# A change to a kernel

A Trainium2 kernel in Tile. Each change is traced through the code before it is run; then its result is given, and at the end why.

## The inputs

From the reference program:

~~~python
D_MODEL = 1024
BATCH = 1
SEQ = 256
DEPTH = 2
HEAD_DIM = 64
GRID_W = 64
Q_BLOCK = 128
EPS = 1e-6
NEG_BIG = -1e30
F_MIN = 1e-6
A_HEADS = 6
A_KV_HEADS = 2
ROPE_THETA = 10000.0
B_HEADS = 4
B_KEY_DIM = 64
B_CHUNK = 64
C_HEADS = 6
C_KV_HEADS = 2
C_BRANCHES = ((128, 1), (512, 4), (2048, 16))
D_FF = 2816
CONV_W = 3
A_W = A_HEADS * HEAD_DIM
B_W = B_HEADS * HEAD_DIM
B_K = B_HEADS * B_KEY_DIM
C_W = C_HEADS * HEAD_DIM
MIX_W = A_W + B_W + C_W
SPLITS = (A_W, A_KV_HEADS * HEAD_DIM, A_KV_HEADS * HEAD_DIM,
          B_K, B_K, B_K, B_W, B_W,
          C_W, C_KV_HEADS * HEAD_DIM, C_KV_HEADS * HEAD_DIM)
IN_W = sum(SPLITS)
CONV_CH = 512
CONV_K = 3
FOX_HEADS = 8
FOX_WIDTH = FOX_HEADS * HEAD_DIM
EVEN_IN = 3 * CONV_CH + 3 * FOX_WIDTH + FOX_HEADS
NSA_GROUPS = 4
NSA_HPG = 4
NSA_HEADS = NSA_GROUPS * NSA_HPG
NSA_WIDTH = NSA_HEADS * HEAD_DIM
NSA_KV = NSA_GROUPS * HEAD_DIM
CMP_LEN = 32
CMP_STRIDE = 16
SLC_LEN = 64
SLC_TOPN = 16
WINDOW = 512
SLC_QCHUNK = 16
def setup_inputs(seed=0):
    out = dict(first_inputs(seed))
    for name, value in second_inputs(seed + 1).items():
        if name != "x":
            out[name + "_2"] = value
    return out
def setup_inputs(seed=0):
    import zlib
    import numpy as np
    out = dict(_drawn_inputs(seed))
    spreads = {}
    factors = {'norm_g': 4.089,
     'a_q_norm': 8.0,
     'a_k_norm': 8.0,
     'b_out_norm': 8.0,
     'c_q_norm': 8.0,
     'c_k_norm': 8.0,
     'conv_b': 5.767,
     'ada_b_2': 5.015,
     'norm_g_2': 2.739,
     'even_q_g_2': 56.248,
     'even_k_g_2': 56.525,
     'odd_b_gate_2': 64.0,
     'odd_q_g_2': 47.817,
     'odd_k_g_2': 43.206,
     'odd_cmp_pos_2': 50.295,
     'rel_table_2': 26.28,
     'even_b_f_2': 30.912,
     'odd_cmp_w1_2': 3.312,
     'odd_cmp_w2_2': 2.738,
     'peer_w_q_2': 3.102,
     'peer_keys_2': 3.149,
     'peer_u_2': 3.807,
     'peer_v_2': 3.122}
    for name, (base, spread) in spreads.items():
        noise = np.random.default_rng([zlib.crc32(name.encode()), seed]).standard_normal(out[name].shape)
        drawn = base * np.exp(spread * noise) if base else spread * noise
        out[name] = jnp.asarray(drawn.astype(out[name].dtype))
    for name, factor in factors.items():
        out[name] = (out[name] * factor).astype(out[name].dtype)
    return out
~~~

## The kernel

This version passes the check below. Parts that the changes do not touch are left out, as marked.

~~~python
from contextlib import ExitStack
from itertools import chain
import math
import numpy as np
import concourse.bass as bass
import concourse.tile as tile
from concourse import mybir
from concourse.masks import make_identity
F32 = mybir.dt.float32
F32R = mybir.dt.float32r
BF16 = mybir.dt.bfloat16
I32 = mybir.dt.int32
# ... lines 13 to 15 left out
OP = mybir.AluOpType
AX = mybir.AxisListType
PSUM = bass.MemoryType.PSUM
S = 256
# ... lines 20 to 22 left out
NEG = -1e30
# ... lines 24 to 33 left out
SPINS = [0.8, 0.8, 0.7, 1.0]
# ... lines 35 to 104 left out
def _vectors(i):
    cols = []
    at = [0]
# ... lines 108 to 145 left out
def _constants():
# ... lines 147 to 190 left out
    oh = np.zeros((33, 384), np.float32)
# ... lines 192 to 198 left out
    nn = np.arange(15)[None, :]
# ... lines 200 to 237 left out
class Prog:
    def __init__(self, tc, A, out, first=0, last=8):
        self.tc, self.nc, self.A, self.out = tc, tc.nc, A, out
        self.first, self.last = first, last
# ... lines 242 to 247 left out
    def pool(self, name, bufs, space=None, side=None):
        kw = {}
        if space is not None:
            kw["space"] = space
        if side is not None:
            kw["side"] = side
        return self.tc.tile_pool(name=name, bufs=bufs, reuse_waits="tile", **kw)
    def vec(self, name, k=None):
        o, n = VEC[name]
        o -= self.vec0
        return self.vecs[:, o : o + n] if k is None else self.vecs[:, o + k : o + k + 1]
# ... lines 259 to 269 left out
    def beside(self, gens, spin):
        self.side += gens
        self.turn, self.spin = 0.0, spin
    def step(self):
# ... lines 274 to 278 left out
    def drain(self, pace=0.0):
        while self.side:
            n = len(self.side)
            self.step()
            self.background(pace)
            if len(self.side) == n:
                self.side.append(self.side.pop(0))
# ... lines 286 to 317 left out
    def psum(self, es, mm, mi, att):
        self.pn = getattr(self, "pn", 0) + 1
        if mm:
            self.mm = es.enter_context(self.pool(name=f"mm{self.pn}", bufs=mm, space=PSUM))
        if mi:
            self.mi = es.enter_context(self.pool(name=f"mi{self.pn}", bufs=mi, space=PSUM))
        if att:
            self.at = es.enter_context(self.pool(name=f"at{self.pn}", bufs=att, space=PSUM))
    def bank(self):
        return self.mm.tile([128, 512], F32, name="mm", tag="mm")
    def bank2(self):
        return self.bank().rearrange("p (a b)->p a b", a=2)
# ... lines 330 to 334 left out
    def mm3(self, ps, w, x, start, stop):
        nc = self.nc
        (wh, wl), (xh, xl) = w, x
        a = nc.tensor.matmul(ps, wh, xh, start=start, stop=False)
        nc.tensor.matmul(ps, wh, xl, start=False, stop=False)
        return a, nc.tensor.matmul(ps, wl, xh, start=False, stop=stop)
    def gemm(self, w, blocks, x, consume, kc=8, early=False):
        blocks = list(blocks)
        if early and self.pre is not None:
            n = min(EARLY, len(blocks))
            self.gemm_early(w, blocks[:n], consume)
            blocks = blocks[n:]
        for b in blocks:
            p = self.bank()[:, 0:S]
            self.gemm_block(p, w, b, x, kc)
            consume(b, p)
    def gemm_block(self, p, w, b, x, kc, first=True, last=True):
# ... lines 352 to 372 left out
    def gemm_v(self, w, hi, lo, V):
        nc = self.nc
        ps = [self.bank() for _ in range(2)]
        for i in range(4):
            raw = self.load(w[i].rearrange("p (k n)->p k n", n=512), [128, 2, 512])
            wh, wl = self.split(raw, [128, 2, 512])
            for q in range(2):
                k = 2 * i + q
                for tb in range(2):
                    t = slice(tb * 128, tb * 128 + 128)
                    self.mm3r(ps[tb], (hi[:, k, t], lo[:, k, t]), (wh[:, q, :], wl[:, q, :]), k == 0, k == 7)
            self.between()
        for tb in range(2):
            nc.scalar.copy(V[:, tb, :], ps[tb])
# ... lines 387 to 392 left out
        nc.scalar.activation(y, src, AF.Abs_reciprocal_sqrt, bias=self.eps[:P, 0:1], scale=inv_n)
# ... lines 394 to 400 left out
        self.nn = getattr(self, "nn", 0) + 1
# ... lines 402 to 430 left out
        ps = self.ssp.tile([128, 512], F32, name="ss", tag="ss")
# ... lines 432 to 437 left out
    def norm(self, l, which):
        nc = self.nc
        first = self.ahead is None
# ... lines 441 to 459 left out
    def residual(self, gate, nxt=None):
# ... lines 461 to 463 left out
        def consume(b, p):
# ... lines 465 to 479 left out
        ps = self.ssp.tile([128, 512], F32, name="ss", tag="ss")
        return ps[:nh, 0:S]
    def head_bc(self, rstd, nh, c):
        ps = self.mi.tile([128, 512], F32, name="mi", tag="mi")
        self.nc.tensor.matmul(ps[:, 0:S], self.selT[:nh, c, :], rstd, start=True, stop=True)
        return ps[:, 0:S]
    def probs_T(self, pool, P0, P1, causal):
        nc = self.nc
        pt = self.mi.tile([128, 2, S], F32, name="mi", tag="mi")
        T = pool.tile([128, 2, S], F32, name="PT", tag="PT", bufs=2)
# ... lines 490 to 500 left out
    def split_o(self, p, hi, lo, c):
        nc = self.nc
        nc.scalar.copy(hi[:, c, :], p)
        nc.vector.tensor_sub(lo[:, c, :], p, hi[:, c, :])
    def mixers(self, l):
        tc, nc, A = self.tc, self.nc, self.A
        self.norm(l, 0)
        with ExitStack() as es:
# ... lines 509 to 522 left out
            qg = big.tile([128, 8, S], F32, name="qg")
            V = big.tile([128, 2, 512], F32, name="V")
# ... lines 525 to 527 left out
            def consume(b, p):
                if b < 4:
                    nc.scalar.activation(f[:, b, :], p, AF.Sigmoid)
                elif b < 6:
                    for e in range(2):
                        h = 2 * (b - 4) + e
                        src = p[64 * e : 64 * e + 64, :]
# ... lines 535 to 548 left out
            oh, ol = self.pair(0)
            def attend(mixer):
                q0 = 4 * mixer
                vo = 384 * mixer
# ... lines 553 to 566 left out
                for c in range(3):
                    o = self.at.tile([128, S], F32, name="o", tag="o")
                    for hf in range(2):
                        yield
                        off = 64 * hf
                        h = 3 * hf + c
                        qT = qg[off : off + 64, q0 + c, :]
                        kT = qg[off : off + 64, q0 + 3, :]
                        sp = self.at.tile([128, 2, S], F32, name="s", tag="s", bufs=2)
                        Pm = wk.tile([128, 2, S], F32, name="P", tag="P")
                        st = wk.tile([128, 8], F32, name="st", tag="st")
                        for qb in range(2):
                            nc.tensor.matmul(sp[:, qb, :], qT[:, qb * 128 : qb * 128 + 128], kT, start=True, stop=True)
                        if mixer == 0:
                            nc.vector.tensor_reduce(out=st[:, 0:2], in_=sp, op=OP.max, axis=AX.X)
                            nc.vector.tensor_scalar(out=st[:, 2:4], in0=st[:, 0:2], scalar1=-0.125, scalar2=None, op0=OP.mult)
                            for qb in range(2):
                                nc.scalar.activation(Pm[:, qb, :], sp[:, qb, :], AF.Exp, bias=st[:, 2 + qb : 3 + qb],
                                                     scale=0.125, accum_out=st[:, 4 + qb : 5 + qb])
                        else:
                            for qb in range(2):
                                nc.vector.tensor_tensor_reduce(
                                    out=Pm[:, qb, :], in0=sp[:, qb, :], in1=dil[:, h, 128 - 128 * qb : 384 - 128 * qb],
                                    scale=1.0, scalar=NEG, op0=OP.add, op1=OP.max, accum_out=st[:, qb : qb + 1])
                            nc.vector.tensor_scalar(out=st[:, 2:4], in0=st[:, 0:2], scalar1=-1.0, scalar2=None, op0=OP.mult)
                            for qb in range(2):
                                nc.scalar.activation(Pm[:, qb, :], Pm[:, qb, :], AF.Exp, bias=st[:, 2 + qb : 3 + qb],
                                                     accum_out=st[:, 4 + qb : 5 + qb])
# ... lines 595 to 598 left out
                        T = self.probs_T(wk, Pm[:, 0, :], Pm[:, 1, :], False)
# ... lines 600 to 610 left out
            self.drain(DRAIN[l])
            gate = self.mod_part(l, 2)
            self.gemm(A[f"wout{l}"], range(8), (oh, ol), self.residual(gate, (l, 1) if self.last > 2 * l + 1 else None))
    def hgrn(self, l, big, wk, f, q, g, V, lev, oh, ol, after):
# ... lines 615 to 634 left out
        at = big.tile([128, 2, 4, S], F32, name="attn")
# ... lines 636 to 642 left out
                ps = self.mi.tile([128, 4, 128], F32, name="mi", tag="mi")
# ... lines 644 to 673 left out
                    ps = self.mi.tile([128, 4, 128], F32, name="mi", tag="mi")
# ... lines 675 to 680 left out
        for c in range(2):
            o = self.mi.tile([128, 512], F32, name="mi", tag="mi")[:, 0:S]
            for e in range(2):
                h = 2 * c + e
                for sb in range(2):
                    nc.tensor.matmul(o[64 * e : 64 * e + 64, :], V[:, sb, 128 + 64 * h : 192 + 64 * h], at[:, sb, h, :],
# ... lines 687 to 690 left out
            nc.vector.scalar_tensor_tensor(out=oc[:, c, :], in0=o, scalar=self.vec(f"bog{l}"), in1=g[:, c, :],
                                           op0=OP.mult, op1=OP.mult)
        rstd = self.rsqrt(wk, ss, 8, S, 1.0 / 64, "Kt")
        for c in range(2):
            bc = self.head_bc(rstd, 8, c)
            nc.vector.tensor_mul(oc[:, c, :], oc[:, c, :], bc)
            nc.scalar.copy(oh[:, 6 + c, :], oc[:, c, :])
            nc.vector.tensor_sub(ol[:, 6 + c, :], oc[:, c, :], oh[:, 6 + c, :])
    def ffn(self, l):
        tc, nc, A = self.tc, self.nc, self.A
        self.norm(l, 1)
        with ExitStack() as es:
            big = es.enter_context(self.pool(name=f"ffn{l}", bufs=1))
            wk = es.enter_context(self.pool(name=f"fwk{l}", bufs=2))
            acp = es.enter_context(self.pool(name=f"acc{l}", bufs=1, space=PSUM))
            ah = big.tile([128, NFF - NROW, S], F32R, name="ah")
            al = big.tile([128, NFF - NROW, S], F32R, name="al")
            cw = [self.vec(f"cw{l}{k}") for k in range(3)]
            cb = self.vec(f"cb{l}")
# ... lines 710 to 713 left out
            def consume(b, p):
# ... lines 715 to 717 left out
                nc.scalar.activation(y, p, AF.Identity, scale=cw[1][:, k : k + 1], bias=cb[:, k : k + 1])
                nc.vector.scalar_tensor_tensor(out=y[:, 1:S], in0=p[:, 0 : S - 1], scalar=cw[0][:, k : k + 1],
                                               in1=y[:, 1:S], op0=OP.mult, op1=OP.add)
                nc.vector.scalar_tensor_tensor(out=y[:, 0 : S - 1], in0=p[:, 1:S], scalar=cw[2][:, k : k + 1],
                                               in1=y[:, 0 : S - 1], op0=OP.mult, op1=OP.add)
                ys[e] = y
                if e == 1:
# ... lines 725 to 733 left out
                    nc.scalar.copy(h, y)
# ... lines 735 to 737 left out
            def down(j):
# ... lines 739 to 741 left out
                for k in range(8):
                    a, _ = self.mm3(accs[k], (w[0][:, k, :], w[1][:, k, :]), rows[j], j == 0 and k % 2 == 0, False)
# ... lines 744 to 747 left out
            self.gemm(A[f"wup{l}"], range(2 * NFF), self.h, consume, early=True)
            gate = self.mod_part(l, 5)
            add = self.residual(gate, (l + 1, 0) if l + 1 < self.last / 2 else None)
            for b in range(8):
                self.gemm_block(accs[b], A[f"wdn{l}"], b, (ah, al), NFF - NROW, first=False, last=b % 2 == 1)
                if b % 2 == 1:
                    add(b - 1, accs[b - 1])
                    add(b, accs[b])
    def even(self):
        tc, nc, A = self.tc, self.nc, self.A
        l = 2
        self.norm(l, 0)
        with ExitStack() as es:
            big = es.enter_context(self.pool(name="ev", bufs=1))
            wk = es.enter_context(self.pool(name="evw", bufs=2))
# ... lines 763 to 767 left out
            qg = big.tile([128, 8, S], F32, name="qg")
            V = big.tile([128, 2, 512], F32, name="V")
            oh, ol = self.pair(0)
            qs = big.tile([128, 1], F32, name="qs")
            nc.vector.tensor_scalar(out=qs, in0=self.vec("eqg"), scalar1=0.125, scalar2=None, op0=OP.mult)
            ss = self.head_ss(16)
            cu = {}
            def consume(b, p):
                if b < 8:
                    sq = wk.tile([128, S], F32, name="hsq", tag="hsq")
                    nc.scalar.activation(sq, p, AF.Square)
                    nc.scalar.activation(qg[:, b, :], p, AF.Copy, scale=(qs if b < 4 else self.vec("ekg")))
                    nc.tensor.matmul(ss, self.sel[:, b, 0:16], sq, start=(b == 0), stop=(b == 7))
                    return
                j, k = divmod(b - 8, 3)
                if k == 0:
                    u = wk.tile([128, S + 2], F32, name="cu", tag="cu")
                    nc.vector.memset(u[:, 0:2], 0.0)
                    nc.scalar.copy(u[:, 2:], p)
                    cu[0] = u
                elif k == 1:
# ... lines 789 to 791 left out
                    w = [self.vec(f"ecw{i}")[:, j : j + 1] for i in range(3)]
                    nc.scalar.activation(y, u[:, 2 : S + 2], AF.Copy, scale=w[2])
                    nc.vector.scalar_tensor_tensor(out=y, in0=u[:, 1 : S + 1], scalar=w[1], in1=y, op0=OP.mult, op1=OP.add)
                    nc.vector.scalar_tensor_tensor(out=y, in0=u[:, 0:S], scalar=w[0], in1=y, op0=OP.mult, op1=OP.add)
                    cu[1] = y
                else:
                    y = cu[1]
                    nc.vector.tensor_mul(y, y, p)
                    nc.scalar.copy(oh[:, j, :], y)
                    nc.vector.tensor_sub(ol[:, j, :], y, oh[:, j, :])
            def attend():
                rstd = self.rsqrt(big, ss, 16, S, 1.0 / 64, "rsh")
                for c in (4, 0, 5, 1, 6, 2, 7, 3):
                    bc = self.head_bc(rstd, 16, c)
                    nc.vector.tensor_mul(qg[:, c, :], qg[:, c, :], bc)
                for c in range(4):
                    o = self.at.tile([128, S], F32, name="o", tag="o")
                    for hf in range(2):
                        yield
                        off = 64 * hf
                        h = 2 * c + hf
                        qT = qg[off : off + 64, c, :]
                        kT = qg[off : off + 64, 4 + c, :]
                        sp = self.at.tile([128, 2, S], F32, name="s", tag="s", bufs=2)
                        Pm = wk.tile([128, 2, S], F32, name="P", tag="P")
                        st = wk.tile([128, 8], F32, name="st", tag="st")
                        for qb in range(2):
                            n = 128 + 128 * qb
                            t = slice(qb * 128, qb * 128 + 128)
                            a = nc.tensor.matmul(sp[:, qb, 0:n], qT[:, t], kT[:, 0:n], start=True, stop=False)
                            z = nc.tensor.matmul(sp[:, qb, 0:n], L2[:, h, t], R2[:, h, 0:n], start=False, stop=True)
# ... lines 823 to 825 left out
                            nc.vector.tensor_tensor_reduce(
                                out=Pm[:, qb, 0:n], in0=sp[:, qb, 0:n], in1=causal[:, S - n :], scale=1.0, scalar=NEG,
                                op0=OP.add, op1=OP.max, accum_out=st[:, qb : qb + 1])
                        nc.vector.tensor_scalar(out=st[:, 2:4], in0=st[:, 0:2], scalar1=-1.0, scalar2=None, op0=OP.mult)
                        for qb in range(2):
                            n = 128 + 128 * qb
                            nc.scalar.activation(Pm[:, qb, 0:n], Pm[:, qb, 0:n], AF.Exp, bias=st[:, 2 + qb : 3 + qb],
                                                 accum_out=st[:, 4 + qb : 5 + qb])
                        nc.vector.reciprocal(st[:, 6:8], st[:, 4:6])
                        for qb in range(2):
                            n = 128 + 128 * qb
                            nc.vector.tensor_scalar(out=Pm[:, qb, 0:n], in0=Pm[:, qb, 0:n], scalar1=st[:, 6 + qb : 7 + qb],
                                                    scalar2=None, op0=OP.mult)
                        T = self.probs_T(wk, Pm[:, 0, :], Pm[:, 1, :], True)
                        nc.tensor.matmul(o[off : off + 64, :], V[:, 0, 64 * h : 64 * h + 64], T[:, 0, :], start=True, stop=False)
                        nc.tensor.matmul(o[off : off + 64, 128:256], V[:, 1, 64 * h : 64 * h + 64], T[:, 1, 128:256],
                                         start=False, stop=True)
                    self.split_o(o, oh, ol, 4 + c)
            self.gemm(A["ewin"], range(8), self.h, consume, early=True)
            self.forget_gates(big, L2, R2)
            self.gemm_v(A["ewv"], *self.h, V)
            self.beside([attend()], SPINS[2])
            self.gemm(A["ewin"], range(8, 20), self.h, consume)
            self.drain(DRAIN[2])
            gate = self.mod_part(l, 2)
            self.gemm(A["ewout"], range(8), (oh, ol), self.residual(gate, (l, 1) if self.last > 5 else None))
    def forget_gates(self, big, L2, R2):
        nc, A = self.nc, self.A
# ... lines 854 to 857 left out
        nc.scalar.copy(wfh, wf)
        nc.vector.tensor_sub(wfl, wf, wfh)
        ps = self.bank2()
        fp = ps[0:8, 0, :]
        for k in range(8):
            self.mm3(fp, (wfh[:, k, :], wfl[:, k, :]), (self.h[0][:, k, :], self.h[1][:, k, :]), k == 0, k == 7)
        lf = big.tile([8, 6, S], F32, name="lf")
        z, a, e, u, w, cum = (lf[:, k, :] for k in range(6))
        nc.vector.tensor_scalar(out=z, in0=fp, scalar1=self.vec("ebf")[0:8], scalar2=None, op0=OP.add)
        nc.vector.tensor_scalar(out=a, in0=z, scalar1=-1.0, scalar2=None, op0=OP.mult)
        nc.vector.tensor_tensor(out=a, in0=a, in1=z, op=OP.max)
        nc.scalar.activation(e, a, AF.Exp, scale=-1.0)
        one = big.tile([8, S], F32, name="one")
        nc.vector.memset(one, 1.0)
        nc.scalar.activation(u, e, AF.Ln, bias=one[:, 0:1])
        nc.vector.tensor_scalar(out=w, in0=e, scalar1=-0.25, scalar2=1.0 / 3, op0=OP.mult, op1=OP.add)
        nc.vector.tensor_mul(w, w, e)
        nc.vector.scalar_tensor_tensor(out=w, in0=w, scalar=-0.5, in1=e, op0=OP.add, op1=OP.mult)
        nc.vector.scalar_tensor_tensor(out=w, in0=w, scalar=1.0, in1=e, op0=OP.add, op1=OP.mult)
# ... lines 877 to 881 left out
        nc.vector.tensor_tensor_scan(out=cum, data0=one, data1=z, initial=0.0, op0=OP.mult, op1=OP.add)
        nc.vector.tensor_scalar(out=a, in0=cum, scalar1=-1.0, scalar2=None, op0=OP.mult)
# ... lines 884 to 887 left out
    def odd(self):
        tc, nc, A = self.tc, self.nc, self.A
        l = 3
        self.norm(l, 0)
        with ExitStack() as es:
            big = es.enter_context(self.pool(name="od", bufs=1))
            wk = es.enter_context(self.pool(name="odw", bufs=2))
            phase = ExitStack()
            self.psum(phase, 4, 3, 0)
# ... lines 897 to 899 left out
            strip = big.tile([128, 16, S], F32, name="strip")
# ... lines 901 to 903 left out
            ps = self.mi.tile([128, 512], F32, name="mi", tag="mi")
# ... lines 905 to 908 left out
            with self.pool(name="odfl", bufs=1) as fp:
                flip = fp.tile([128, 128], F32, name="flip")
                nc.scalar.dma_start(flip, A["c_flip"])
                for k in range(8):
                    rows = fp.tile([128, 2, S], F32, name="rows", tag="rows", bufs=2)
                    nc.scalar.dma_start(rows, bass.AP(tensor=self.scratch.tensor, offset=self.scratch.offset + 768 * k,
                                                      ap=[[1, 128], [384, 2], [1, S]]))
                    ps = self.mi.tile([128, 512], F32, name="mi", tag="mi")
                    nc.tensor.matmul(ps, flip, rows, start=True, stop=True)
                    nc.scalar.copy(strip[:, 2 * k : 2 * k + 2, :], ps.rearrange("p (a b)->p a b", a=2))
            cmask = big.tile([128, 2, 15], F32, name="cmask")
            nc.scalar.dma_start(cmask, A["c_cmp"].rearrange("p (a b)->p a b", a=2))
            w1 = big.tile([128, 2, 16, 64], F32, name="w1")
            nc.scalar.dma_start(w1, A["ocw1"].rearrange("p (a b c)->p a b c", a=2, b=16))
            w2 = big.tile([64, 2, 64], F32, name="w2")
            nc.scalar.dma_start(w2, A["ocw2"].rearrange("p (a b)->p a b", a=2))
            kk = [big.tile([128, 4, S], F32, name=f"kk{i}") for i in range(2)]
            ks = big.tile([128, 2, S], F32, name="ks")
            kw = big.tile([128, 2, S], F32, name="kw")
            kcn = big.tile([128, 2, 16], F32, name="kcn")
            qg = big.tile([128, 8, S], F32, name="qg")
            V = big.tile([128, 2, 512], F32, name="V")
            oh, ol = self.pair(0)
            qs = big.tile([128, 1], F32, name="qs")
            nc.vector.tensor_scalar(out=qs, in0=self.vec("oqg"), scalar1=0.125, scalar2=None, op0=OP.mult)
            dst = [(ks, 0, "okg1"), (ks, 1, "okg1"), (kw, 0, "okg2"), (kw, 1, "okg2")]
            def consume(b, p):
                if b < 4:
                    t = kk[b // 2]
                    for e in range(2):
                        gi = 2 * (b % 2) + e
                        src = p[64 * e : 64 * e + 64, :]
                        nc.scalar.copy(t[0:64, gi, :], src)
                        nc.vector.tensor_copy(t[64:128, gi, 0 : S - 1], src[:, 1:S])
                    return
                n = b - 4
                sq = wk.tile([128, S], F32, name="hsq", tag="hsq")
                nc.scalar.activation(sq, p, AF.Square)
                if n < 4:
                    t, i, gname = dst[n]
                    nc.scalar.activation(t[:, i, :], p, AF.Copy, scale=self.vec(gname))
                else:
# ... lines 951 to 974 stand in the diff
                for kv in range(2):
                    ps = self.mi.tile([128, 512], F32, name="mi", tag="mi")
                    hp = ps[0:64, 0:60]
                    for c in range(16):
                        bl = wk.tile([128, 4, 15], F32, name="bl", tag="bl")
                        src = kk[kv][:, :, bass.DynSlice(2 * c, 15, step=16)]
                        nc.vector.tensor_scalar(out=bl, in0=src, scalar1=self.vec(f"pos{kv}", c), scalar2=None, op0=OP.add)
                        if c % 4 == 0:
                            yield
                        nc.tensor.matmul(hp, w1[:, kv, c, :], bl.rearrange("p a b->p (a b)"), start=(c == 0), stop=(c == 15))
                    hid = wk.tile([64, 64], F32, name="hid", tag="hid")
                    nc.vector.memset(hid, 0.0)
                    nc.scalar.activation(hid.rearrange("p (a b)->p a b", a=4)[:, :, 0:15],
                                         hp.rearrange("p (a b)->p a b", a=4), AF.Gelu_apprx_tanh)
                    if kv == 0:
                        p2 = self.mi.tile([128, 512], F32, name="mi", tag="mi")
                        sqp = wk.tile([64, 64], F32, name="csq", tag="csq")
                        nc.tensor.matmul(p2[0:64, 0:64], w2[:, 0, :], hid, start=True, stop=True)
                        nc.scalar.activation(sqp, p2[0:64, 0:64], AF.Square)
                        kcu = wk.tile([64, 64], F32, name="kcu", tag="kcu")
                        nc.vector.tensor_scalar(out=kcu, in0=p2[0:64, 0:64], scalar1=self.vec("okg0")[0:64], scalar2=None, op0=OP.mult)
                        p3 = self.mi.tile([128, 512], F32, name="mi", tag="mi")
                        nc.tensor.matmul(p3[0:64, 0:64], self.ones[0:64, 0:64], sqp, start=True, stop=True)
                        rc = self.rsqrt(wk, p3[0:64, 0:64], 64, 64, 1.0 / 64, "rsc")
                        nc.vector.tensor_mul(kcu, kcu, rc)
                        for gi in range(4):
                            nc.vector.tensor_copy(kcn[64 * (gi % 2) : 64 * (gi % 2) + 64, gi // 2, :], kcu[:, 16 * gi : 16 * gi + 16])
                    else:
                        for gi in range(4):
# ... lines 1004 to 1009 stand in the diff
                    bc = self.head_bc(rstd, 24, n)
                    t = dst[n][0][:, dst[n][1], :] if n < 4 else qg[:, n - 4, :]
# ... lines 1012 to 1085 stand in the diff
        tc, nc, A = self.tc, self.nc, self.A
        l = 2 + i
        self.norm(l, 1)
        with ExitStack() as es:
            tail = es.enter_context(self.pool(name=f"pt{i}", bufs=1)).tile([128, NE - NH, S], F32, name="tail")
            q = tail[:, 0:8, :]
            def consume(b, p):
                nc.scalar.copy(q[:, b, :], p)
            self.gemm(A[f"pwq{i}"], range(8), self.h, consume, early=True)
            nc.scalar.dma_start(self.park[i], self.X.rearrange("p c t->p (c t)"))
            self.close_scratch()
            self.xs.close()
            H = es.enter_context(self.pool(name=f"pe{i}", bufs=1)).tile([128, NH, S], F32, name="H")
            es2 = ExitStack()
            wk = es2.enter_context(self.pool(name=f"pw{i}", bufs=1, side="right"))
            keys = wk.tile([128, S], F32, name="keys")
            nc.scalar.dma_start(keys, A[f"pk{i}"])
            def chunk(j, n=1):
                return H[:, j : j + n, :] if j < NH else tail[:, j - NH : j - NH + n, :]
            def pieces(j0, j1):
                out = []
                if j0 < min(j1, NH):
                    out.append((H[:, j0 : min(j1, NH), :], j0, min(j1, NH)))
                if max(j0, NH) < j1:
                    out.append((tail[:, max(j0, NH) - NH : j1 - NH, :], max(j0, NH), j1))
                return out
            ijg = wk.tile([128, 3, S], F32, name="ijg")
            tasks = self.topk_tasks(i, wk, wk, q, keys, ijg)
            n_top = sum(c for c, _ in tasks)
            half = len(tasks) // 2
            spent = 0.0
            def scatter(t0, n):
                ps = self.mi.tile([128, 4, 128], F32, name="mi", tag="mi")
                a = wk.tile([128, 4, 128], F32, name="ohi", tag="ohi", bufs=2)
                for t in range(4):
                    nc.scalar.activation(a[:, t, :], self.iotab, AF.Abs, bias=ijg[:, 0, t0 + t : t0 + t + 1])
                nc.scalar.activation(a, a, AF.Relu, bias=self.ones[:, 0:1], scale=-1.0)
                for t in range(4):
                    b = wk.tile([128, 128], F32, name="ohj", tag="ohj", bufs=2)
                    tt = slice(t0 + t, t0 + t + 1)
                    nc.vector.tensor_scalar(out=b, in0=self.iotab, scalar1=ijg[:, 1, tt], scalar2=ijg[:, 2, tt],
                                            op0=OP.is_equal, op1=OP.mult)
# ... lines 1128 to 1131 left out
                for hv, j0, j1 in pieces(n, NE):
                    nc.scalar.copy(hv[:, :, t0 : t0 + 4].rearrange("p j t->p t j"), ps[:, :, j0:j1])
            T = 0
            ps = None
            for j in range(NE):
                if j % 2 == 0:
                    ps = self.bank2()
                raw = self.load(A[f"pu{i}"][j].rearrange("p (k n)->p k n", n=128), [128, 8, 128])
                w = self.split(raw, [128, 8, 128])
                for k in range(8):
                    a, z = self.mm3(ps[:, j % 2, :], (w[0][:, k, :], w[1][:, k, :]),
# ... lines 1143 to 1146 left out
                while tasks and spent < n_top * (j + 1) / J_TOP:
                    cost, task = tasks.pop(0)
                    spent += cost
                    task()
                if j % 2 == 1:
                    hj = chunk(j - 1, 2)
                    if T < S:
                        nc.scalar.activation(hj[:, :, T:], ps[:, :, T:], AF.Gelu_apprx_tanh)
                    if T:
                        nc.scalar.activation(ps[:, :, 0:T], ps[:, :, 0:T], AF.Gelu_apprx_tanh)
                        nc.vector.tensor_mul(hj[:, :, 0:T], hj[:, :, 0:T], ps[:, :, 0:T])
                ready = S if not tasks else 128 if len(tasks) <= half else 0
                while T < min(ready, S * (j - J_W0) / (NE - 2.0 - J_W0)):
                    scatter(T, j + 1 if j % 2 == 1 else j)
                    T += 4
            while T < S:
                scatter(T, NE)
                T += 4
            es2.close()
            with ExitStack() as es3:
                self.xs = ExitStack()
                self.open_x(self.xs, self.park[i])
                wk = self.csp = es3.enter_context(self.pool(name=f"pz{i}", bufs=3))
                self.pace = 0.5
                acc = [self.bank2() for _ in range(4)]
                for j in range(NE):
# ... lines 1173 to 1176 left out
                    nc.scalar.copy(ph, chunk(j)[:, 0, :])
                    nc.vector.tensor_sub(pl, chunk(j)[:, 0, :], ph)
                    prev = None
                    for k in range(8):
                        a, _ = self.mm3(acc[k // 2][:, k % 2, :], (w[0][:, k, :], w[1][:, k, :]), (ph, pl),
# ... lines 1182 to 1188 left out
                add = self.residual(gate, (3, 0) if i == 0 and self.last > 6 else None)
                for k in range(8):
                    add(k, acc[k // 2][:, k % 2, :])
    def topk_tasks(self, i, big, wk, q, keys, ijg):
# ... lines 1193 to 1202 left out
        def heads(tb, h):
            def f():
                ps = self.mi.tile([128, 512], F32, name="mi", tag="mi")
                nc.tensor.matmul(ps[:, 0:S], q[:, h, tb * 128 : tb * 128 + 128], keys, start=True, stop=True)
# ... lines 1207 to 1216 left out
                nc.vector.tensor_tensor(out=c, in0=sv[:, 0, h, :].unsqueeze(2).to_broadcast([128, 16, 16]),
                                        in1=sv[:, 1, h, :].unsqueeze(1).to_broadcast([128, 16, 16]), op=OP.add)
# ... lines 1219 to 1224 left out
        def index(tb):
# ... lines 1226 to 1230 left out
        def lookup(p, hh):
            io = self.iotab[:, 0:16]
            eq = wk.tile([128, 2, 16, 16], BF16, name="eq", tag="eq", bufs=1)
            for e in range(2):
# ... lines 1235 to 1237 left out
                nc.vector.tensor_tensor(out=eq[:, e], in0=eq[:, e],
                                        in1=sif[:, p, h, :].unsqueeze(1).to_broadcast([128, 16, 16]), op=OP.mult)
            nc.vector.tensor_reduce(out=res[:, p, 32 * hh : 32 * hh + 32].rearrange("p (a b)->p a b", a=2),
                                    in_=eq, op=OP.add, axis=AX.X)
        def finish(tb):
            g = res[:, 2, :].rearrange("p (h k)->p h k", h=8)
            nc.vector.tensor_tensor(out=g, in0=cv, in1=cv[:, :, 0:1].to_broadcast([128, 8, 16]), op=OP.subtract)
            nc.scalar.activation(g, g, AF.Exp)
            nc.vector.tensor_reduce(out=sm[:, 0, :], in_=g, op=OP.add, axis=AX.X)
            nc.vector.reciprocal(sm[:, 1, :], sm[:, 0, :])
            nc.vector.tensor_tensor(out=g, in0=g, in1=sm[:, 1, :].unsqueeze(2).to_broadcast([128, 8, 16]), op=OP.mult)
            ps = self.mi.tile([128, 512], F32, name="mi", tag="mi")
            for k in range(3):
                nc.tensor.transpose(ps[:, 128 * k : 128 * k + 128], res[:, k, :], self.ident)
            for k in range(3):
                nc.scalar.activation(ijg[:, k, tb * 128 : tb * 128 + 128], ps[:, 128 * k : 128 * k + 128], AF.Copy,
                                     scale=-1.0 if k == 0 else 1.0)
        out = []
        for tb in range(2):
            out += [(4.2, heads(tb, h)) for h in range(8)]
            out.append((1.0, lambda tb=tb: index(tb)))
            out += [(2.0, lambda p=p, hh=hh: lookup(p, hh)) for p in range(2) for hh in range(4)]
            out.append((0.8, lambda tb=tb: finish(tb)))
# ... lines 1261 to 1268 left out
    def lower_bounds(self, pool):
        nc = self.nc
        lbt = pool.tile([128, 6, 4], F32, name="lbt")
        b0, b1 = self.vec("lb0"), self.vec("lb1")
# ... lines 1273 to 1276 left out
        nc.scalar.activation(lbt[:, 2:4, :], lbt[:, 2:4, :], AF.Exp)
        nc.vector.tensor_add(lbt[:, 4, :], lbt[:, 2, :], lbt[:, 3, :])
        nc.vector.reciprocal(lbt[:, 4, :], lbt[:, 4, :])
        nc.vector.tensor_mul(lbt[:, 5, :], lbt[:, 3, :], lbt[:, 4, :])
        nc.vector.tensor_scalar(out=lbt[:, 4, :], in0=lbt[:, 5, :], scalar1=-1.0, scalar2=1.0, op0=OP.mult, op1=OP.add)
        self.lower = [(lbt[:, 0, :], None), (lbt[:, 5, :], lbt[:, 4, :])]
    def build(self):
        tc, nc, A = self.tc, self.nc, self.A
        with ExitStack() as es:
            self.cp = es.enter_context(self.pool(name="const", bufs=1))
            self.ssp = es.enter_context(self.pool(name="ss", bufs=1, space=PSUM))
# ... lines 1288 to 1290 left out
            self.ident = cp.tile([128, 128], F32, name="ident")
# ... lines 1292 to 1298 left out
            make_identity(nc, self.ident)
# ... lines 1300 to 1307 left out
            layers = range(self.first // 2, (self.last + 1) // 2)
            self.ada = [(l, o) for l in layers for o in range(48)]
            self.xs, vs = ExitStack(), None
            for st in range(self.first, self.last):
                if vs is None or st == 4:
                    if vs is not None:
                        vs.close()
                    vs = ExitStack()
                    vp = vs.enter_context(self.pool(name=f"vec{st // 4}", bufs=1))
                    self.load_vectors(vp, st // 4)
                    if st < 4:
                        self.lower_bounds(vp)
                if st == self.first:
                    self.open_x(self.xs, A["xT"])
                    self.open_scratch()
                with ExitStack() as ws:
                    self.weights(ws, *WBUFS[st])
                    if st != 6:
                        self.psum(ws, *BANKS[st])
                    self.pace = PACE[st]
                    stages[st]()
                if st == 5 and self.last > 6:
# ... lines 1330 to 1333 left out
            self.xs.close()
            vs.close()
# ... lines 1336 to 1340 left out
    A = {}
# ... lines 1342 to 1344 left out
        A[name] = nc.dram_tensor(n, a.shape, mybir.dt.from_np(a.dtype), kind="ExternalInput").ap()
# ... lines 1346 to 1352 left out
~~~

## The check

Each version is built for the chip and then run in the instruction-level simulator with its race detector on. The run must end, and the outputs must be finite and agree with the reference within bounds. A version can fail by a data race, a semaphore race, a deadlock, NaN or inf, wrong values, a read of memory that it has not written, or a refusal by the build. The simulator fills memory that was never written with NaN and refuses most reads of bytes that still belong to an earlier tile. Tile gives a tile its slot at its first write; tiles of one tag take their slots in the order in which the code first writes them, while other ready work may be reordered; a deadlock over slots is found when the kernel is built.

## Change 1, to the kernel above

~~~diff
--- before.py
+++ after.py
@@ -951,24 +951,6 @@
                     nc.scalar.activation(qg[:, n - 4, :], p, AF.Copy, scale=qs)
                 nc.tensor.matmul(ss, self.sel[:, n, :], sq, start=(n == 0), stop=(n == 11))
             ss = self.head_ss(24)
-            self.gemm(A["owin"], range(16), self.h, consume, early=True)
-            wg = big.tile([128, 8, 48], F32, name="wg")
-            nc.scalar.dma_start(wg, A["owg"].rearrange("p (k n)->p k n", n=48))
-            wgh = big.tile([128, 8, 48], F32R, name="wgh")
-            wgl = big.tile([128, 8, 48], F32R, name="wgl")
-            nc.scalar.copy(wgh, wg)
-            nc.vector.tensor_sub(wgl, wg, wgh)
-            ps = self.bank2()
-            for k in range(8):
-                self.mm3(ps[0:48, 0, :], (wgh[:, k, :], wgl[:, k, :]), (self.h[0][:, k, :], self.h[1][:, k, :]), k == 0, k == 7)
-            gt = big.tile([48, S], F32, name="gt")
-            nc.scalar.activation(gt, ps[0:48, 0, :], AF.Sigmoid, bias=self.vec("obg")[0:48])
-            gates = big.tile([128, 2, 48], F32, name="gates")
-            ps = self.mi.tile([128, 512], F32, name="mi", tag="mi")
-            for tb in range(2):
-                nc.tensor.transpose(ps[:, 64 * tb : 64 * tb + 48], gt[:, tb * 128 : tb * 128 + 128], self.ident[0:48, 0:48])
-            for tb in range(2):
-                nc.vector.tensor_copy(gates[:, tb, :], ps[:, 64 * tb : 64 * tb + 48])
             vcx = big.tile([128, 4, 64], F32, name="vcx")
             nc.gpsimd.memset(vcx, 0.0)
             def compress():
@@ -1004,6 +986,27 @@
                             p2 = self.mi.tile([128, 512], F32, name="mi", tag="mi")
                             nc.tensor.matmul(p2[0:16, 0:64], hid[:, 16 * gi : 16 * gi + 16], w2[:, 1, :], start=True, stop=True)
                             nc.vector.tensor_copy(vcx[0:15, gi, :], p2[0:15, 0:64])
+            self.gemm(A["owin"], range(8), self.h, consume, early=True)
+            self.beside([compress()], 1.0)
+            self.gemm(A["owin"], range(8, 16), self.h, consume)
+            self.drain()
+            wg = big.tile([128, 8, 48], F32, name="wg")
+            nc.scalar.dma_start(wg, A["owg"].rearrange("p (k n)->p k n", n=48))
+            wgh = big.tile([128, 8, 48], F32R, name="wgh")
+            wgl = big.tile([128, 8, 48], F32R, name="wgl")
+            nc.scalar.copy(wgh, wg)
+            nc.vector.tensor_sub(wgl, wg, wgh)
+            ps = self.bank2()
+            for k in range(8):
+                self.mm3(ps[0:48, 0, :], (wgh[:, k, :], wgl[:, k, :]), (self.h[0][:, k, :], self.h[1][:, k, :]), k == 0, k == 7)
+            gt = big.tile([48, S], F32, name="gt")
+            nc.scalar.activation(gt, ps[0:48, 0, :], AF.Sigmoid, bias=self.vec("obg")[0:48])
+            gates = big.tile([128, 2, 48], F32, name="gates")
+            ps = self.mi.tile([128, 512], F32, name="mi", tag="mi")
+            for tb in range(2):
+                nc.tensor.transpose(ps[:, 64 * tb : 64 * tb + 48], gt[:, tb * 128 : tb * 128 + 128], self.ident[0:48, 0:48])
+            for tb in range(2):
+                nc.vector.tensor_copy(gates[:, tb, :], ps[:, 64 * tb : 64 * tb + 48])
             def scale():
                 rstd = self.rsqrt(wk, ss, 24, S, 1.0 / 64, "rsh")
                 for n in range(12):
@@ -1012,74 +1015,97 @@
                     nc.vector.tensor_mul(t, t, bc)
                     if n % 4 == 3:
                         yield
-            self.beside([scale(), compress()], SPINS[3])
-            self.gemm_v(A["owv"], *self.h, V)
-            self.drain()
-            phase.close()
-            self.psum(phase, 0, 0, 1)
             Pcs = [big.tile([128, 2, 128], F32, name=f"Pc{k}") for k in range(2)]
             for t in Pcs:
                 nc.gpsimd.memset(t, 0.0)
             ncm = (7, 15)
-            for c8 in range(8):
-                o = self.at.tile([128, S], F32, name="o", tag="o")
-                for hf in range(2):
-                    off = 64 * hf
-                    gi = 2 * (c8 // 4) + hf
-                    h = 4 * gi + c8 % 4
-                    gc = gi // 2
-                    r = slice(off, off + 64)
-                    qT = qg[r, c8, :]
-                    P = wk.tile([128, 2, 2, S], F32, name="P", tag="P")
-                    Pc = Pcs[hf]
-                    st = wk.tile([128, 3, 8], F32, name="st", tag="st")
-                    views = []
-                    for qb in range(2):
-                        n = 128 + 128 * qb
-                        t = slice(qb * 128, qb * 128 + 128)
-                        nn = ncm[qb]
-                        if qb == 0:
-                            sp = [self.at.tile([128, 2, S], F32, name="s", tag="s", bufs=4) for _ in range(2)]
-                        nc.tensor.matmul(sp[qb][:, 0, 0:n], qT[:, t], ks[r, gc, 0:n], start=True, stop=True)
-                        nc.tensor.matmul(sp[qb][:, 1, 0:n], qT[:, t], kw[r, gc, 0:n], start=True, stop=True)
-                        sc = sp[0][:, qb, 128:144]
-                        nc.tensor.matmul(sc, qT[:, t], kcn[r, gc, :], start=True, stop=True)
-                        bias = strip[:, h, S - n :]
-                        cb = strip[:, h, bass.DynSlice(159 - 128 * qb, nn, step=16)]
-                        for k, (dst_, src_, b_) in enumerate(((Pc[:, qb, 0:nn], sc[:, 0:nn], cb),
-                                                              (P[:, qb, 0, 0:n], sp[qb][:, 0, 0:n], bias),
-                                                              (P[:, qb, 1, 0:n], sp[qb][:, 1, 0:n], bias))):
-                            views.append((k, qb, dst_))
-                            nc.vector.tensor_tensor_reduce(out=dst_, in0=src_, in1=b_, scale=1.0, scalar=NEG,
-                                                           op0=OP.add, op1=OP.max, accum_out=st[:, k, qb : qb + 1])
-                    nc.vector.tensor_scalar(out=st[:, :, 2:4], in0=st[:, :, 0:2], scalar1=-1.0, scalar2=None, op0=OP.mult)
-                    for k, qb, v in views:
-                        nc.scalar.activation(v, v, AF.Exp, bias=st[:, k, 2 + qb : 3 + qb],
-                                             accum_out=st[:, k, 4 + qb : 5 + qb])
-                    nc.vector.reciprocal(st[:, :, 6:8], st[:, :, 4:6])
-                    nc.vector.tensor_mul(st[:, :, 6:8], st[:, :, 6:8],
-                                         gates[:, :, 3 * h : 3 * h + 3].rearrange("p q k->p k q"))
-                    for k, qb, v in views:
-                        w = st[:, k, 6 + qb : 7 + qb]
-                        if k:
-                            nc.vector.tensor_scalar(out=v, in0=v, scalar1=w, scalar2=None, op0=OP.mult)
-                        else:
-                            nc.vector.scalar_tensor_tensor(out=v, in0=v, scalar=w, in1=cmask[:, qb, 0 : ncm[qb]],
-                                                           op0=OP.mult, op1=OP.mult)
-                    T = wk.tile([128, 2, 512], F32, name="T", tag="T")
-                    for k in range(2):
-                        pt = self.at.tile([128, 512], F32, name="pt", tag="pt", bufs=2)
-                        for i, src in enumerate((P[:, 0, k, 0:128], P[:, 1, k, 0:128], P[:, 1, k, 128:256], Pc[:, k, :])):
-                            nc.tensor.transpose(pt[:, 128 * i : 128 * i + 128], src, self.ident)
+            live = {}
+            def weigh(h):
+                c8, hf = divmod(h, 2)
+                gi = 2 * (c8 // 4) + hf
+                h4 = 4 * gi + c8 % 4
+                gc = gi // 2
+                r = slice(64 * hf, 64 * hf + 64)
+                qT = qg[r, c8, :]
+                P = wk.tile([128, 2, 2, S], F32, name="P", tag="P")
+                Pc = Pcs[hf]
+                st = wk.tile([128, 3, 8], F32, name="st", tag="st")
+                views = []
+                sp = [self.at.tile([128, 2, S], F32, name="s", tag="s") for _ in range(2)]
+                for qb in range(2):
+                    n = 128 + 128 * qb
+                    t = slice(qb * 128, qb * 128 + 128)
+                    nn = ncm[qb]
+                    nc.tensor.matmul(sp[qb][:, 0, 0:n], qT[:, t], ks[r, gc, 0:n], start=True, stop=True)
+                    nc.tensor.matmul(sp[qb][:, 1, 0:n], qT[:, t], kw[r, gc, 0:n], start=True, stop=True)
+                    sc = sp[0][:, qb, 128:144]
+                    nc.tensor.matmul(sc, qT[:, t], kcn[r, gc, :], start=True, stop=True)
+                    bias = strip[:, h4, S - n :]
+                    cb = strip[:, h4, bass.DynSlice(159 - 128 * qb, nn, step=16)]
+                    for k, (dst_, src_, b_) in enumerate(((Pc[:, qb, 0:nn], sc[:, 0:nn], cb),
+                                                          (P[:, qb, 0, 0:n], sp[qb][:, 0, 0:n], bias),
+                                                          (P[:, qb, 1, 0:n], sp[qb][:, 1, 0:n], bias))):
+                        views.append((k, qb, dst_))
+                        nc.vector.tensor_tensor_reduce(out=dst_, in0=src_, in1=b_, scale=1.0, scalar=NEG,
+                                                       op0=OP.add, op1=OP.max, accum_out=st[:, k, qb : qb + 1])
+                nc.vector.tensor_scalar(out=st[:, :, 2:4], in0=st[:, :, 0:2], scalar1=-1.0, scalar2=None, op0=OP.mult)
+                for k, qb, v in views:
+                    nc.scalar.activation(v, v, AF.Exp, bias=st[:, k, 2 + qb : 3 + qb],
+                                         accum_out=st[:, k, 4 + qb : 5 + qb])
+                nc.vector.reciprocal(st[:, :, 6:8], st[:, :, 4:6])
+                nc.vector.tensor_mul(st[:, :, 6:8], st[:, :, 6:8],
+                                     gates[:, :, 3 * h4 : 3 * h4 + 3].rearrange("p q k->p k q"))
+                for k, qb, v in views:
+                    w = st[:, k, 6 + qb : 7 + qb]
+                    if k:
+                        nc.vector.tensor_scalar(out=v, in0=v, scalar1=w, scalar2=None, op0=OP.mult)
+                    else:
+                        nc.vector.scalar_tensor_tensor(out=v, in0=v, scalar=w, in1=cmask[:, qb, 0 : ncm[qb]],
+                                                       op0=OP.mult, op1=OP.mult)
+                live[h] = P, Pc
+            def collect(h):
+                c8, hf = divmod(h, 2)
+                gi = 2 * (c8 // 4) + hf
+                r = slice(64 * hf, 64 * hf + 64)
+                P, Pc = live.pop(h)
+                if hf == 0:
+                    live["o"] = self.ot.tile([128, S], F32, name="o", tag="o", bufs=1)
+                o = live["o"]
+                T = wk.tile([128, 2, 512], F32, name="T", tag="T")
+                for k in range(2):
+                    pt = self.ot.tile([128, 512], F32, name="pt", tag="pt", bufs=2)
+                    for i, src in enumerate((P[:, 0, k, 0:128], P[:, 1, k, 0:128], P[:, 1, k, 128:256], Pc[:, k, :])):
+                        nc.tensor.transpose(pt[:, 128 * i : 128 * i + 128], src, self.ident)
+                    if k == 0:
                         nc.scalar.copy(T[:, k, :], pt)
-                    nc.tensor.matmul(o[r, :], vcx[:, gi, :], T[:, :, 384:512], start=True, stop=False)
-                    for k in range(2):
-                        vo = 256 * k + 64 * gi
-                        nc.tensor.matmul(o[r, :], V[:, 0, vo : vo + 64], T[:, k, 0:256], start=False, stop=False)
-                        nc.tensor.matmul(o[r, 128:256], V[:, 1, vo : vo + 64], T[:, k, 256:384], start=False, stop=(k == 1))
-                self.split_o(o, oh, ol, c8)
+                    else:
+                        nc.vector.tensor_copy(T[:, k, :], pt)
+                nc.tensor.matmul(o[r, :], vcx[:, gi, :], T[:, :, 384:512], start=True, stop=False)
+                for k in range(2):
+                    vo = 256 * k + 64 * gi
+                    nc.tensor.matmul(o[r, :], V[:, 0, vo : vo + 64], T[:, k, 0:256], start=False, stop=False)
+                    nc.tensor.matmul(o[r, 128:256], V[:, 1, vo : vo + 64], T[:, k, 256:384], start=False, stop=(k == 1))
+                if hf == 1:
+                    self.split_o(o, oh, ol, c8)
+            def first():
+                weigh(0)
+                yield
+                weigh(1)
+                yield
             phase.close()
-            self.psum(es, 6, 0, 0)
+            self.at = es.enter_context(self.pool(name="ods", bufs=4, space=PSUM))
+            self.psum(phase, 2, 1, 0)
+            self.beside([chain(scale(), first())], SPINS[3])
+            self.gemm_v(A["owv"], *self.h, V)
+            self.drain()
+            phase.close()
+            self.ot = phase.enter_context(self.pool(name="odo", bufs=1, space=PSUM))
+            for h in range(16):
+                if 0 < h < 15:
+                    weigh(h + 1)
+                collect(h)
+            phase.close()
+            self.psum(es, 3, 0, 0)
             gate = self.mod_part(l, 2)
             self.gemm(A["owout"], range(8), (oh, ol), self.residual(gate, (l, 1) if self.last > 7 else None))
     def peer(self, i):
~~~

### Trace

1. Hunks in order.
   - Hunk 1 removes from after `ss = self.head_ss(24)` the 16-block `gemm` and the gate block (`wg`, `wgh`, `wgl`, `gt`, `gates`, one `mm` bank, one `mi` bank).
   - Hunk 2, after `compress`, adds `gemm` over `range(8)`, `beside([compress()], 1.0)`, `gemm` over `range(8, 16)`, `drain()`, then the same gate block.
   - Hunk 3 moves `Pcs` ahead of `gemm_v`, splits the head loop into `weigh` and `collect` joined by `live`, and adds `first()`. It opens PSUM pool `ods` (tag `s`, 4), `psum(phase, 2, 1, 0)`, then `odo` (`o` 1, `pt` 2), finally `psum(es, 3, 0, 0)`. The `k == 1` copy of `pt` moves to VectorE.

2. Does `compress` run before its inputs exist? It reads `kk[kv]`, filled by `consume` when `b < 4`: `t = kk[b // 2]`. The first `gemm` emits b = 0..7 before `beside`. Column 255 of the lower half is not written (`0 : S - 1`). The last read is `DynSlice(2 * c, 15, step=16)`, at most 30 + 14*16 = 254, so column 255 is never touched. `vcx`, `w1`, `w2` and `kcn` are declared above. The inputs are in place.

3. Are the `mi` slots enough in `compress`? The pool there is still `psum(phase, 4, 3, 0)`. For kv = 0: `hp`, `p2`, `p3` make three tiles, and none waits for a fourth. For kv = 1: `hp` is read into `hid` before the four `p2`, which rotate. `scale` no longer shares these slots, and the gate block's `mi` tile follows `drain()`. No cycle arises.

4. Could the statistics accumulation be broken by the interleaving? `ss` takes `start=(n == 0)` at b = 4 and `stop=(n == 11)` at b = 15, with `compress` matmuls between. The Trainium skill's PSUM page says a starting matmul clears bits only in its own 2 KiB bank and quadrants. `hp`, `p2`, `p3` are `mi` banks, `ss` is in `ssp`. Another clear in the `ss` bank would need another `ss` tile, and `compress` takes none: its `rsqrt` reads `p3`. The sum is kept.

5. Bank totals, with `ssp` holding 1 throughout. First part: 1 + 4 + 3 = 8. After `phase.close()`: `ods` 4 (each `[128, 2, S]` F32 is 2*256*4 = 2048 bytes, one bank), `mm` 2, `mi` 1, and 1: 8. Then `phase.close()` and `odo`: 1 + 4 + 1 + 2 = 8. Finally 1 + 4 + 3 = 8. `ods` lives in `es` and is opened before the second set of `phase` pools, so closing `phase` pops what lies on top. `psum` with `att` 0 leaves `self.at` on `ods`. The space fits exactly.

6. Does the second phase stall? `gemm_v` takes `ps = [self.bank() for _ in range(2)]`, both `mm` slots, held to its final copies. Beside it, `scale` uses one `mi` tile at a time: `bc` is read by `tensor_mul` before the next `head_bc` writes. `weigh` uses only `ods`. Neither calls `self.bank()`. What `between` and the background emit is left out; nothing printed there takes an `mm` bank. On the printed lines no cycle is found.

7. Is `first` run only after scaling? `chain(scale(), first())` exhausts `scale` (12 groups, yields at n = 3, 7, 11) before `weigh(0)`. `chain` is imported at the top. `ks`, `kw` and all eight `qg` chunks are therefore multiplied, in code order, before the score matmuls, and Tile tracks these as read-after-write. `gates` was emitted before `scale` was queued, and `kcn` was finished by the first `drain()`. `Pcs` memsets precede as well.

8. Loop by hand. `first` emits `weigh(0)` and `weigh(1)`: `s` slots 0..3, `P` slots 0 and 1, `Pcs[0]` and `Pcs[1]`.
   - h = 0: no weigh; `collect(0)` reads P(0), `Pcs[0]`.
   - h = 1: `weigh(2)` takes the `P` slot of P(0) and writes `Pcs[0]`, both last read by the already emitted `collect(0)`; then `collect(1)`.
   - h = 7: `weigh(8)` after `collect(6)`, then `collect(7)`.
   - h = 14: `weigh(15)`, `collect(14)`; h = 15: `collect(15)`.
   
   Heads 0..15 are weighed once and collected once. At most two `P` are live against `bufs=2`. Would `weigh(h+1)` before `collect(h)` wait on an unemitted release? Its `P` and `Pc` belonged to head h-1, already collected. It does not.

9. Indices: old `c8`, `hf` equal `divmod(h, 2)`, and `h4 = 4 * gi + c8 % 4` replaces the old `h` in `strip` and `gates`. For h = 15: c8 = 7, hf = 1, gi = 3, h4 = 15, `gates[:, :, 45:48]` in 48. `ncm` gives 7 and 15 columns; the remainder of `Pc` stays zero from the memset. Every head writes the same `ncm` columns of a `Pc`, so no stale column appears.

10. `o`: allocated at hf = 0, kept in `live["o"]`, drained by `split_o` at hf = 1 before the next one is written, so one slot serves. hf = 1 starts on partitions 64..127, and the skill's zero region covers only written quadrants, so rows 0..63 keep their sums. The first matmul covers all 256 columns before `o[r, 128:256]` accumulates. `pt` uses two slots with copies before the following head.

11. New operand: `nc.vector.tensor_copy(T[:, k, :], pt)` reads fp32 PSUM and writes SBUF, which the skill's PSUM access table allows to VectorE. ScalarE works meanwhile on the other `pt`, a different bank. All 512 columns of `pt` are written by four transposes of 128.

12. `V` is complete: `collect` is emitted after `gemm_v` and its two copies. At the end the projection uses 3 `mm` banks where it had 6. Its `gemm` consumes each block before taking the next; `mod_part` and `residual` are partly left out, and their printed lines hold no third bank. `phase` had no `mi` at this place before either, so `self.mi` cannot be newly missing there.

13. Weighing: no printed line gives a race, an unwritten read, a bad index or an over-full memory. The riskiest new access is `weigh(h+1)` overwriting `Pcs` and a `P` slot while an earlier head is uncollected; `collect(h-1)` emitted in the preceding trip for that parity closes it. The tight `mm` pool of 2 beside hidden background work is the remaining doubt. The forecast is that the version passes.

Verdict before the run: it passes the check (chance of passing: 86 in 100).

### Result

The version passed the check.

## Why change 1 passed

A near version read memory that it had not written, or went out of bounds:

~~~text
RuntimeError: Attempt to read data for sbuf tensor kcn_21164 (id: 2894) accessed memory that's potentially conflicting with
  - H_10650 (line 1121, 
~~~

From that version to this one (the hunks that bear on the fault; one other is left out):

~~~diff
--- before.py
+++ after.py
@@ -1005,4 +987,25 @@
                             nc.tensor.matmul(p2[0:16, 0:64], hid[:, 16 * gi : 16 * gi + 16], w2[:, 1, :], start=True, stop=True)
                             nc.vector.tensor_copy(vcx[0:15, gi, :], p2[0:15, 0:64])
+            self.gemm(A["owin"], range(8), self.h, consume, early=True)
+            self.beside([compress()], 1.0)
+            self.gemm(A["owin"], range(8, 16), self.h, consume)
+            self.drain()
+            wg = big.tile([128, 8, 48], F32, name="wg")
+            nc.scalar.dma_start(wg, A["owg"].rearrange("p (k n)->p k n", n=48))
+            wgh = big.tile([128, 8, 48], F32R, name="wgh")
+            wgl = big.tile([128, 8, 48], F32R, name="wgl")
+            nc.scalar.copy(wgh, wg)
+            nc.vector.tensor_sub(wgl, wg, wgh)
+            ps = self.bank2()
+            for k in range(8):
+                self.mm3(ps[0:48, 0, :], (wgh[:, k, :], wgl[:, k, :]), (self.h[0][:, k, :], self.h[1][:, k, :]), k == 0, k == 7)
+            gt = big.tile([48, S], F32, name="gt")
+            nc.scalar.activation(gt, ps[0:48, 0, :], AF.Sigmoid, bias=self.vec("obg")[0:48])
+            gates = big.tile([128, 2, 48], F32, name="gates")
+            ps = self.mi.tile([128, 512], F32, name="mi", tag="mi")
+            for tb in range(2):
+                nc.tensor.transpose(ps[:, 64 * tb : 64 * tb + 48], gt[:, tb * 128 : tb * 128 + 128], self.ident[0:48, 0:48])
+            for tb in range(2):
+                nc.vector.tensor_copy(gates[:, tb, :], ps[:, 64 * tb : 64 * tb + 48])
             def scale():
                 rstd = self.rsqrt(wk, ss, 24, S, 1.0 / 64, "rsh")
@@ -1093,5 +1096,5 @@
             self.at = es.enter_context(self.pool(name="ods", bufs=4, space=PSUM))
             self.psum(phase, 2, 1, 0)
-            self.beside([scale(), compress(), first()], SPINS[3])
+            self.beside([chain(scale(), first())], SPINS[3])
             self.gemm_v(A["owv"], *self.h, V)
             self.drain()
~~~

The place most likely to break is the order of `compress`, `scale` and the head-0 and head-1 scores, the last of which are now emitted beside `gemm_v`. `weigh` reads `kcn[r, gc, :]` in `nc.tensor.matmul(sc, qT[:, t], kcn[r, gc, :], start=True, stop=True)`; only `compress` writes `kcn`.

Here `self.beside([compress()], 1.0)` is followed by `self.drain()`, so those writes are emitted before `first` exists. `chain(scale(), first())` then emits the scaling of `ks`, `kw` and `qg` before `weigh(0)`.

The near version queued `[scale(), compress(), first()]` as three side generators. `first` could emit `weigh(0)` before `compress` had emitted its copies into `kcn`. The message names the read of `kcn` and bytes of `H`, a tile of `peer`, so the space was inherited and not yet written by `kcn`. The message as printed does not show the reading instruction; the `sc` matmul is the only printed line that reads `kcn`. How `step` advances a generator is left out; the alternation is in `drain`. Unscaled operands would give wrong values, not this refusal, since `ks`, `kw` and `qg` were already written; no run shows it.

The deciding rule comes from the code and the check: a read emitted before the write in program order gets no dependency on it, and the simulator refuses most reads of bytes that still belong to an earlier tile.

On a chip. No chip run of this version is shown, and a pass in the simulator leaves that open.

The trace in hindsight. Step 7 decided it: `kcn` "was finished by the first `drain()`", and `chain` puts scaling before `weigh(0)`. Step 2 says "Column 255 of the lower half is not written"; the unwritten column is in partitions 64 to 127, by `t[64:128, gi, 0 : S - 1]`. Its bound of 254 recounts correctly. Step 13 ranks `Pcs` reuse as riskiest; the near run points to the `kcn` order, which step 7 had already closed. Steps 6 and 12 rested on left-out parts of `between`, `mod_part` and `residual`; the pass settles their doubts about `mm` slots for this build.

To carry over. When work is moved into side generators that are emitted alternately, check for every tile one generator reads and another writes that its writer is emitted earlier, for example by a drain or a chain, since list order alone does not order them.
